# A change to a kernel

A Trainium2 kernel in raw Bass. Each change is traced through the code before it is run; then its result is given, and at the end why.

## The inputs

From the reference program:

~~~python
D_MODEL = 1024
BATCH = 1
SEQ = 1024
DEPTH = 1
DEC_BATCH = 8
DEC_SEQ = 4
PAST_LEN = 4096
PAGE_SIZE = 128
MLA_HEADS = 16
QK_NOPE = 64
QK_ROPE = 32
V_HEAD = 64
Q_LORA = 384
KV_LORA = 256
ROPE_THETA = 10000.0
Q_BLOCK = 128
ATTN_SCALE = (QK_NOPE + QK_ROPE) ** -0.5
SSM_EXPAND = 2
D_INNER = SSM_EXPAND * D_MODEL
SSM_HEADDIM = 64
SSM_HEADS = D_INNER // SSM_HEADDIM
SSM_GROUPS = 4
SSM_STATE = 128
CONV_WIDTH = 4
CONV_DIM = D_INNER + 2 * SSM_GROUPS * SSM_STATE
SSD_CHUNK = 256
D_FF = ((8 * D_MODEL // 3 + 255) // 256) * 256
ALPHA = (2.0 * DEPTH) ** 0.25
BETA = (8.0 * DEPTH) ** -0.25
IN_SPLITS = (Q_LORA, KV_LORA, QK_ROPE, D_INNER, CONV_DIM, SSM_HEADS, 2 * D_MODEL)
IN_OFFSETS = tuple(sum(IN_SPLITS[:i + 1]) for i in range(len(IN_SPLITS) - 1))
D_IN_PROJ = sum(IN_SPLITS)
kernel_name = "hybrid_mla_ssd_gated_deepnorm_step"
~~~

The reference program's inputs, by name, type and shape:

~~~text
x_prompt: float32 [1, 1024, 1024]
x_sample: float32 [8, 4, 1024]
cache_ckv: float32 [1, 320, 128, 256]
cache_kpe: float32 [1, 320, 128, 32]
state_ssm: float32 [1, 8, 32, 64, 128]
state_conv: float32 [1, 8, 3, 3072]
page_table: int32 [8, 32]
w_in: float32 [1, 1024, 7872]
b_gate: float32 [1, 2048]
q_norm_g: float32 [1, 384]
kv_norm_g: float32 [1, 256]
w_uq: float32 [1, 384, 1536]
w_ukv: float32 [1, 256, 2048]
conv_w: float32 [1, 4, 3072]
conv_b: float32 [1, 3072]
dt_bias: float32 [1, 32]
a_log: float32 [1, 32]
d_skip: float32 [1, 32]
ssm_norm_g: float32 [1, 2048]
w_branch_a: float32 [1, 1024, 1024]
w_branch_b: float32 [1, 2048, 1024]
w_out: float32 [1, 1024, 1024]
ln1_g: float32 [1, 1024]
ln1_b: float32 [1, 1024]
w_ffn_gate: float32 [1, 1024, 2816]
w_ffn_up: float32 [1, 1024, 2816]
w_ffn_down: float32 [1, 2816, 1024]
ln2_g: float32 [1, 1024]
ln2_b: float32 [1, 1024]
~~~

## The kernel

This version passes the check below. Parts that the changes do not touch are left out, as marked.

~~~python
from contextlib import ExitStack, contextmanager
import math
import numpy as np
import concourse.bass as bass
from concourse import mybir
F32 = mybir.dt.float32
F32R = mybir.dt.float32r
BF16 = mybir.dt.bfloat16
I32 = mybir.dt.int32
ALU = mybir.AluOpType
ACT = mybir.ActivationFunctionType
AX = mybir.AxisListType.X
P = 128
# ... lines 14 to 22 left out
DI, SH, SP_, SG, SN = 2048, 32, 64, 4, 128
CONV, CW = DI + 2 * SG * SN, 4
# ... lines 25 to 37 left out
        self.sem, self.n, self.loops = sem, 0, []
# ... lines 39 to 43 left out
    def adds(self, by):
        self.n += by
        return by
    def next(self, by=1):
        self.n += by
        return self.value()
# ... lines 50 to 72 left out
LEAD = 6
UNITS = {1: 6, 2: 18, 3: 74, 4: 74, 5: 74, 6: 74}
TOTAL_UNITS = 74 + 6 * 4 + 8 + 6 * (FF // 256)
def constants():
# ... lines 77 to 82 left out
    c = {"ident": np.eye(P), "ones": np.ones((P, P))}
# ... lines 84 to 91 left out
    c["after"] = np.where(at[None, :] <= at[:, None], 0.0, -1e30)
# ... lines 93 to 103 left out
    names = ["ident", "ones", "causal", "causal_s", "same_s", "after", "spread", "eighth", "batch", "newkeys", "fold"]
# ... lines 105 to 114 left out
def build(nc, a, o, stop=99, debug=None):
    sems = {}
    taken = {"yt_full0": ("x_full0", 48), "yt_full1": ("x_full1", 32), "gt_full0": ("st_full", 48),
# ... lines 118 to 132 left out
             "std_ready": ("pre_ready", 36), "inv_done": ("cb_read", 36), "squares_added": ("bf_ready", 2), "tile_read": ("bt_read", 36), "uk_turned": ("norm_rooted", 2), "uk_ready": ("norm_inverted", 2), "lat_ready": ("norm_row", 6),
             "qlat_ready": ("norm_read", 6), "tok_ready": ("prod_ready", 32)}
    def sem(name):
        if name in taken:
            return sem(taken[name][0])
        if name not in sems:
            sems[name] = nc.alloc_semaphore(name)
        return sems[name]
# ... lines 141 to 152 left out
        if debug is not None and name in debug:
# ... lines 154 to 178 left out
    def const(name):
        at, n = where[name]
        return cst[:, at:at + n]
    ident, ones = const("ident"), const("ones")
    V_GATE, V_QN, V_KVN, V_SSM, V_L1G, V_L1B, V_L2G, V_L2B, V_END = 0, 16, 19, 21, 37, 45, 53, 61, 69
    ps = nc.alloc_psum_tensor("ps", [P, 8, 512], F32)
# ... lines 185 to 195 left out
    d_q = scratch("d_q", [HEADS, QH, TOK])
    d_k = scratch("d_k", [HEADS, NOPE, SEQ])
    d_v = scratch("d_v", [HEADS, P, SEQ // P * VH])
    d_kr = scratch("d_kr", [ROPE, TOK])
    d_kvs = scratch("d_kvs", [KL, NS])
    d_small = scratch("d_small", [SH, TOK])
    d_y = scratch("d_y", [DI, TOK])
    d_att = scratch("d_att", [HEADS * VH, TOK])
    d_acum = scratch("d_acum", [SH, TOK])
    d_x = scratch("d_x", [D_MODEL, TOK])
    w_in = a["w_in"][0]
    w_uq, w_ukv = a["w_uq"][0], a["w_ukv"][0]
    w_a, w_b, w_o = a["w_branch_a"][0], a["w_branch_b"][0], a["w_out"][0]
    w_g, w_u, w_d = a["w_ffn_gate"][0], a["w_ffn_up"][0], a["w_ffn_down"][0]
    ar = Arena(floor)
    xst = [ar(f"xst{b}", [P, D_MODEL]) for b in range(4)]
    rows = ar("rows", [V_END, P])
    drow = ar("drow", [DI // P, 2])
    drow2 = ar("drow2", [DI // P, P])
    ar = Arena(floor)
    small = ar("small", [P, TOK])
    cq = ar("cq", [P, 3, TOK])
    ckv = ar("ckv", [P, 2, TOK])
    qn_hi, qn_lo = ar("qn_hi", [P, 3, TOK], F32R), ar("qn_lo", [P, 3, TOK], F32R)
    kn_hi, kn_lo = ar("kn_hi", [P, 2, TOK], F32R), ar("kn_lo", [P, 2, TOK], F32R)
    rope_t = ar("rope_t", [P, 2, TOK])
    sq = ar("sq", [P, 2, TOK])
    rs = ar("rs", [P, 2, TOK])
    tokst = [sq[:, b, 0:KL + ROPE] for b in range(2)]
    qh = [cq[:, 0], cq[:, 1]]
    kvh = [ckv[:, b, 0:SEQ] for b in range(2)]
    rot, qr = rs[:, 1], [rs[:, 0], ar("qr1", [P, TOK])]
    nstat, ninv = ar("nstat", [P, TOK // TS]), ar("ninv", [P, TOK // TS])
    vst = [t.rearrange("p a n -> p (a n)")[:, 0:4 * 512].rearrange("p (h a n) -> p h a n", h=4, n=VH) for t in (cq[:, 0:2], sq[:, :])]
    R2 = P
    SET_USES = 15
    VBANK = (2, 6, 5, 7)
    R0, R1 = NOPE, QH
    low = floor - 2 * 64 * (-(-KT * TOK * 4 // 64))
    HG = SH // SG
    at_conv = floor + 6 * 64 * (-(-TOK * 4 // 64))
    NCONV = CONV // P
    ar = Arena(floor)
    dt_, acs, dte, cdb = (ar(n, [P, 9, SH]) for n in ("dt_", "acs", "dte", "cdb"))
    cdp = ar("cdp", [P, DI // P, NB])
    at_z = ar.at
    dtr = ar("dtr", [SH, TOK])
    act_ = ar("act_", [SH, TOK])
    hb = ar("hb", [P, 2, SH])
    da, sp_u, sp_z, sp_w, sp_p = (ar(n, [P, 9, SH]) for n in ("da", "sp_u", "sp_z", "sp_w", "sp_p"))
    assert ar.at <= at_conv
    ar = Arena(at_conv)
    at_st = ar.at
    st = ar("st", [CW + 1 + NB * (CW - 1), CONV])
    at_cw = ar.at
    cw = ar("cw", [P, NCONV, CW + 1 + NB * (CW - 1)])
    xraw = [ar(f"xraw{b}", [P, CW - 1 + TOK]) for b in range(2)]
    xs7 = [ar(f"xs7{b}", [P, NB, CW - 1 + NT]) for b in range(2)]
    at_cv = ar.at
    cv = [ar(f"cv{b}", [P, TOK]) for b in range(2)]
    at_so = ar.at
    so = [ar(f"so{b}", [P, TOK]) for b in range(2)]
    at_ccol = ar.at
    ccol = ar("ccol", [P, NCONV, (NB + 1) * (CW - 1)])
    at_crow = ar.at
    crow = ar("crow", [(NB + 1) * (CW - 1), CONV])
    at_xo = ar.at
    xo = ar("xo", [P, 4, TOK])
    SETS, NEWS = 3, 4
    s_x, s_b, s_c, s_a = {}, {}, {}, {}
    def load_set(l, n):
        s_x[l], s_b[l], s_c[l] = ar(f"s_x{l}", [P, 4, n]), ar(f"s_b{l}", [P, n]), ar(f"s_c{l}", [P, n])
        s_a[l] = ar(f"s_a{l}", [P, HG, n])
    ar = Arena(at_z)
    zo = [ar(f"zo{b}", [P, TOK]) for b in range(2)]
    load_set(0, P)
# ... lines 272 to 277 stand in the diff
    s_e[0], s_g[0] = ar("s_e0", [P, HG, P]), ar("s_g0", [P, HG, P])
    s_xd[0], s_xe[0] = ar("s_xd0", [P, HG, SP_]), ar("s_xe0", [P, HG, SP_])
    assert ar.at <= at_cw
    ar = Arena(at_cw)
    s_g[1], s_xd[1] = ar("s_g1", [P, HG, P]), ar("s_xd1", [P, HG, SP_])
    s_y[0], s_y[1] = ar("s_y0", [P, 4, P]), ar("s_y1", [P, 4, P])
    assert ar.at <= at_cv
    ar = Arena(at_cv)
    s_e[1] = ar("s_e1", [P, HG, P])
    s_u = [ar(f"s_u{b}", [2 * NS, 2 * P]) for b in range(2)]
    UPD = ((0, 2, 0), (NS, 6, 0), (0, 2, P), (NS, 6, P))
    assert ar.at <= at_so
    ar = Arena(at_so)
    s_new = [ar(f"s_new{b}", [P, 4, P]) for b in range(NEWS)]
    assert ar.at <= at_ccol
    ar = Arena(at_ccol)
    s_xe[1] = ar("s_xe1", [P, HG, SP_])
    assert ar.at <= at_crow
    ar = Arena(at_crow)
    s_in = [ar(f"s_in{b}", [P, 4, P]) for b in range(NEWS)]
    s_it = ar("s_it", [P, 4, P])
    stout = ar("stout", [P, 4, P])
    assert ar.at <= at_xo
    ar = Arena(at_xo)
    load_set(1, P)
    load_set(2, P)
    state = ar("state", [P, HG, SP_])
    ar = Arena(low)
    QG = NB * HEADS
    HT = HEADS * NT
    kvb = [ar("kvb0", [P, NPG, KL]), None]
    kpb = [ar("kpb0", [P, NPG, ROPE]), None]
    at_wkv = ar.at
    wkv = ar("wkv", [P, 2, HEADS * P])
    at_kvt = ar.at
    kvt = ar("kvt", [P, 2, NPG, P])
    kpt = ar("kpt", [P, NPG // 4, P])
    qall = ar("qall", [P, NB, 3, HT])
    kns = ar("kns", [P, 2, NS])
    krs = ar("krs", [P, NS])
    kts = ar("kts", [P, KL])
    pgi, pgf = ar("pgi", [P, NB], I32), ar("pgf", [P, 2, NB])
    pgx = ar("pgx", [P, 2, NB], mybir.dt.uint32)
    qcur = [ar(f"qcur{b}", [P, 6, HT]) for b in range(2)]
    mx5, rowsum5 = ar("mx5", [P, 5]), ar("rowsum5", [P, 5])
    mrow, nrow, nshift, nmax, total, ri_ = (ar(n, [P, 1]) for n in ("mrow", "nrow", "nshift", "nmax", "total", "ri_"))
    snew = ar("snew", [HT, NS])
    at_g = ar.at
    kvb[1], kpb[1] = ar("kvb1", [P, NPG, KL]), ar("kpb1", [P, NPG, ROPE])
    NBK = NPG // 2
    prb = ar("prb", [P, NBK + 1, P])
    at_prt = ar.at + 704
    ar = Arena(at_prt)
    prt = ar("prt", [P, NBK + 1, P])
    oseq = ar("oseq", [P, NB, KL])
    ar = Arena(at_kvt)
    olat = ar("olat", [P, 2, HEADS, NS])
    oats = ar("oats", [P, HEADS // 2, NS])
    qb, kb, vb = [], [], []
    ar = Arena(low)
    for pp in range(2):
        qk = ar if pp else Arena(base)
        qb.append([qk(f"qb{pp}{h}", [QH, SEQ]) for h in range(2)])
        kb.append([qk(f"kb{pp}{h}", [QH, SEQ]) for h in range(2)])
        if pp == 1:
# ... lines 343 to 349 stand in the diff
    qps = ar("qps", [ROPE, HEADS, NS])
    assert ar.at <= at_kvt + 2 * NPG * P * 4
    ar = Arena(at_g)
    pr = [[ar(f"pr{G}{i}", [P, (4 * G + 4 - i // 2) * P]) for i in range(8)] for G in range(2)]
    ptb = [[ar(f"ptb{slot}{h}", [P, 512]) for h in range(2)] for slot in range(2)]
    att = ar("att", [P, SEQ])
    rowmax, negmax, rowsum, rowinv = (ar(n, [P, 16]) for n in ("rowmax", "negmax", "rowsum", "rowinv"))
    NQ = SEQ // P
    ar = Arena(low)
    yt = [ar(f"yt{b}", [P, TOK]) for b in range(2)]
    gt = [ar(f"gt{b}", [P, TOK]) for b in range(2)]
    yz = ar("yz", [P, 4, TOK])
    assert ar.at <= at_wkv
    ahi, alo = ar("ahi", [P, KT, TOK], F32R), ar("alo", [P, KT, TOK], F32R)
    mm = ar("mm", [P, KT, TOK])
    assert ar.at >= at_g
    assert ar.at + 3 * TOK * 4 <= at_prt
    srow, sq2, murow, rsrow = ar("srow", [P, TOK]), ar("sq2", [P, 2, TOK]), ar("murow", [P, TOK]), ar("rsrow", [P, TOK])
    stat, inv = ar("stat", [P, TOK // TS]), ar("inv", [P, TOK // TS])
    at_part = ar.at
    part, gnorm = ar("part", [P, TOK]), [rsrow, ar("gnorm1", [P, TOK])]
    ar = Arena(low)
    fhi, flo = ar("fhi", [P, 4, TOK], F32R), ar("flo", [P, 4, TOK], F32R)
    ar = Arena(at_part)
    gain, offset = ar("gain", [P, D_MODEL]), ar("offset", [P, D_MODEL])
    moments, halves = ar("moments", [P, 9, 2]), ar("halves", [P, 9, 2, 6])
    deviation, factor = ar("deviation", [P, 9]), ar("factor", [P, 9])
    sq4 = [sq2[:, 0], sq2[:, 1], srow[:, :], murow[:, :]]
    fg = [sq2[:, 0], sq2[:, 1]]
    ff = [srow, rsrow]
    ytok = [Arena(low + 34048 + b * 4096)(f"ytok{b}", [P, D_MODEL]) for b in range(9)]
# ... lines 381 to 387 stand in the diff
    def step_of(g, c):
        return 9 * g + c, (9 * g + c) % 2, (8 * g + c) % SETS if c < 8 else SETS, P if c < 8 else NS
    block = nc.Block()
    o_ckv = [o["ckv_prompt"][0, 0], o["ckv_sample"][0].rearrange("b t c -> (b t) c")]
    o_kpe = [o["kpe_prompt"][0, 0], o["kpe_sample"][0].rearrange("b t c -> (b t) c")]
    ctx = ExitStack()
    ctx.enter_context(block)
    @block.sync
    def _(sp):
        k = Counts()
        for name, by in credit.items():
            sp.sem_inc(sem(name), by)
        first = where["ones"][0] + where["ones"][1]
        sp.dma_start(cst[:, 0:first], a["table"][:, 0:first]).then_inc(sem("ident_full"), 16)
        unit = [0]
        def weights(pieces):
            s = unit[0] % RAW
            if unit[0] >= RAW:
                sp.wait_ge(sem("unit_split"), k["unit_split"].next())
            for view, src in pieces:
                sp.dma_start(view(raw[:, s]), src).then_inc(sem(f"raw_full{s}"), k[f"raw_full{s}"].adds(16))
            unit[0] += 1
        def columns(n):
            return lambda r: r.rearrange("p (k n) -> p k n", n=n)
        def tile_of(w, col, n=P):
            return w[:, bass.ds(col, n)].rearrange("(k p) n -> p k n", p=P)
        def x_tile(t):
            src = a["x_prompt"][0, t * P:(t + 1) * P, :] if t < 8 else a["x_sample"].rearrange("b t d -> (b t) d")
            sp.dma_start(xst[t % 4][0:src.shape[0], :], src).then_inc(sem(f"x_full{t % 4}"), k[f"x_full{t % 4}"].adds(16))
        weights([(columns(P), tile_of(w_in, C_KV))])
        for t in range(3):
            x_tile(t)
        weights([(columns(P), tile_of(w_in, C_KV + P))])
        x_tile(3)
        for name, at, n in (("b_gate", V_GATE, 16), ("q_norm_g", V_QN, 3), ("kv_norm_g", V_KVN, 2),
                            ("ssm_norm_g", V_SSM, 16), ("ln1_g", V_L1G, 8), ("ln1_b", V_L1B, 8),
                            ("ln2_g", V_L2G, 8), ("ln2_b", V_L2B, 8)):
            sp.dma_start(rows[at:at + n, :], a[name][0].rearrange("(n p) -> n p", p=P)).then_inc(sem("rows_full"), 16)
        sp.dma_start(drow[:, :], a["d_skip"][0].rearrange("(n p) -> n p", p=2)).then_inc(sem("rows_full"), 16)
        for t in range(4, 9):
            sp.wait_ge(sem("x_turned"), k["x_turned"].next())
            x_tile(t)
        def small_unit():
            def part(j):
                return lambda r: r.rearrange("p (k n) -> p k n", n=P)[:, :, 32 * j:32 * j + 32]
            weights([(part(0), tile_of(w_in, C_DT, 32)), (part(1), tile_of(w_in, C_DT, 32)),
                     (part(2), tile_of(w_in, C_PE, 32))] +
                    [(lambda r, h=h: part(3)(r)[:, :, 16 * h:16 * h + 16], tile_of(w_in, C_PE + 16 * (1 - h), 16)) for h in range(2)])
        for j in range(3):
            weights([(columns(P), tile_of(w_in, C_Q + j * P))])
        small_unit()
        sp.dma_start(cst[:, first:], a["table"][:, first:]).then_inc(sem("cst_full"), 16)
        for j, (r0, r1) in enumerate(((0, R1), (R0, R2))):
            sp.dma_start(rope_t[r0:r1, j, :], a["rope"][j, r0:r1, :]).then_inc(sem("rope_full"), k["rope_full"].adds(16))
        with looped(sp, 2, {k["unit_split"]: 4} | {k[f"raw_full{s}"]: 16 for s in range(RAW)}) as i:
            for j in range(4):
                weights([(lambda r: r[:, 0:3 * 2 * QH].rearrange("p (k n) -> p k n", k=3),
                          tile_of(w_uq, (i * 4 + j) * 2 * QH, 2 * QH))])
        unit[0] += 4
        for j in range(4):
            weights([(columns(512), tile_of(w_ukv, j * 512, 512))])
        if stop < 3:
            return
        sp.wait_ge(sem("unit_done"), 14)
        sp.dma_start(st[0:CW, :], a["conv_w"][0]).then_inc(sem("st_full"), 16)
        sp.dma_start(st[CW:CW + 1, :], a["conv_b"]).then_inc(sem("st_full"), 16)
        sp.dma_start(st[CW + 1:, :], a["state_conv"][0].rearrange("b t c -> (b t) c")).then_inc(sem("st_full"), 16)
        def unit_of(n):
            if n < NCONV:
                weights([(columns(P), tile_of(w_in, C_XBC + (n + DI // P) % NCONV * P))])
            else:
                weights([(columns(P), tile_of(w_in, (C_Z if n < NCONV + 16 else C_G - DI) + (n - NCONV) * P))])
        for n in range(6):
            unit_of(n)
        sp.wait_ge(sem("so_stored0"), 2 * 16)
        sp.wait_ge(sem("stored"), 48)
# ... lines 464 to 470 left out
        def step(g, c):
# ... lines 472 to 478 left out
            for dst, src in ((s_x[l][:, :, 0:n], d_xbc[bass.ds(g * 512, 512), at].rearrange("(j p) n -> p j n", p=P)),
                             (s_b[l][:, 0:n], d_xbc[bass.ds(g * P + DI, P), at]),
                             (s_c[l][:, 0:n], d_xbc[bass.ds(g * P + DI + SG * SN, P), at]),
                             (s_a[l][:, :, 0:n], d_acum[bass.ds(g * HG, HG), at].partition_broadcast(P))):
                sp.dma_start(dst, src).then_inc(sem(f"step_full{l}"), k[f"step_full{l}"].adds(16))
        def old_state(g, q):
            if 8 * g + q >= NEWS:
                sp.wait_ge(sem("new_out"), 8 * g + q - NEWS + 1)
# ... lines 487 to 505 left out
        for i in range(LEAD):
# ... lines 507 to 509 left out
        for g in range(SG):
            for c in range(8):
# ... lines 512 to 517 left out
                elif g < SG - 1:
# ... lines 519 to 566 left out
                sp.wait_ge(sem("s_ready"), k["s_ready"].next(16))
# ... lines 568 to 586 left out
        sp.wait_ge(sem("s_ready"), k["s_ready"].next(16))
# ... lines 588 to 635 left out
    def _(pool):
# ... lines 637 to 708 left out
        for i in range(LEAD):
# ... lines 710 to 712 left out
        for g in range(SG):
# ... lines 714 to 717 left out
            for q in range(8):
                if third_with(g, q):
                    third()
                if q == 5 and g < SG - 1:
# ... lines 722 to 742 left out
        pool.wait_ge(sem("s_ready"), HEADS * NQ)
# ... lines 744 to 755 left out
    def _(pe):
# ... lines 757 to 763 left out
        def turn_x(t):
# ... lines 765 to 767 left out
            for j in range(KT):
                last = pe.transpose(x_banks(t)[:, j], xst[t % 4][0:n, j * P:(j + 1) * P], ident[0:n, 0:n])
# ... lines 770 to 794 left out
        pe.transpose(ps[:, 6, 0:V_END], rows[:, :], ident[0:V_END, 0:V_END])
        pe.wait_ge(sem("drow_wide"), 1)
        pe.transpose(ps[:, 6, 128:144], drow2[:, :], ident[0:16, 0:16]).then_inc(sem("vecs_turned"), 1)
# ... lines 798 to 834 left out
        def norm_rows(c):
# ... lines 836 to 839 left out
            for t in range(CH // TS):
                at = c * (CH // TS) + t
                last = pe.matmul(ps[:, 7 - c % 2, t * TS:(t + 1) * TS], ninv[0:TS, at:at + 1].broadcast_to([TS, P]), ident[0:TS, 0:TS],
# ... lines 843 to 859 left out
        def key_tile(i):
# ... lines 861 to 867 left out
            for j in range(2):
                pe.transpose(ps[0:n, 6 + i % 2, j * P:(j + 1) * P], ckv[:, j, i * P:i * P + n], ident[:, :])
            last = pe.transpose(ps[0:n, 6 + i % 2, KL:KL + ROPE], small[R0:R1, i * P:i * P + n], ident[R0:R1, R0:R1])
# ... lines 871 to 904 left out
        for v in range(2):
            for j in range(NCONV // 2):
                n = CW + 1 + NB * (CW - 1)
                last = pe.transpose(ps[:, 6 + v, j * n:(j + 1) * n], st[:, (v * 12 + j) * P:(v * 12 + j + 1) * P],
                                    ident[0:n, 0:n])
# ... lines 910 to 916 left out
        for i in range(9):
            n = P if i < 8 else NS
            last = pe.transpose(ps[0:n, 6, i * SH:(i + 1) * SH], dtr[:, i * P:i * P + n], ident[0:SH, 0:SH])
# ... lines 920 to 923 left out
        pe.matmul(ps[:, 7, 0:256], const("causal"), flat(da), start=True, stop=True)
        pe.matmul(ps[0:NS, 7, 256:288], const("causal_s")[0:NS], da[0:NS, 8], start=True, stop=True)
        pe.matmul(ps[:, 6, 0:256], ones, flat(da), start=True, stop=True)
        last = pe.matmul(ps[0:NS, 6, 256:288], const("same_s")[0:NS], da[0:NS, 8], start=True, stop=True)
# ... lines 928 to 930 left out
        for i in range(8):
            last = pe.matmul(ps[0:SH, 7 - i // 4, i % 4 * P:(i % 4 + 1) * P], da[:, i, :], const("causal"), start=True, stop=True)
# ... lines 933 to 935 left out
        last = pe.matmul(ps[0:SH, 7, 0:NS], da[0:NS, 8, :], const("causal_s")[0:NS], start=True, stop=True)
# ... lines 937 to 939 left out
        spread = const("spread")
# ... lines 941 to 949 left out
        def third():
# ... lines 951 to 956 left out
            if t >= LEAD - 1:
# ... lines 958 to 967 left out
        def ssm_pre(g, c):
# ... lines 969 to 976 left out
            for j in range(4):
                pe.transpose(ps[0:n, XT, j * P:(j + 1) * P], s_x[l][:, j, 0:n], ident)
            pe.transpose(ps[0:n, BC, 0:P], s_b[l][:, 0:n], ident)
            pe.matmul(ps[0:n, BC, P:P + n], s_b[l][:, 0:n], s_c[l][:, 0:n], start=True, stop=True).then_inc(sem("pre_ready"), k["pre_ready"].adds(1))
        def ssm_main(g, c):
# ... lines 982 to 985 left out
            elif g:
                pe.wait_ge(sem("new_out"), k["new_out"].next())
# ... lines 988 to 1000 left out
        def old_state(q):
            pe.wait_ge(sem(f"si_full{q % NEWS}"), k[f"si_full{q % NEWS}"].next(16))
            for j in range(4):
                last = pe.transpose(ps[:, IT, j * P:(j + 1) * P], s_in[q % NEWS][:, j], ident)
            last.then_inc(sem("it_turned"), k["it_turned"].adds(1))
        def ssm_samples(g):
            _, b, _, _ = step_of(g, 8)
            pe.wait_ge(sem("state_ready"), k["state_ready"].next())
            for j in range(4):
                last = pe.transpose(ps[:, PR, j * P:(j + 1) * P], state[:, 2 * j:2 * j + 2].rearrange("p h q -> p (h q)"), ident)
# ... lines 1011 to 1020 left out
            for q in range(NB):
# ... lines 1022 to 1033 left out
                if q:
                    pe.wait_ge(sem("new_out"), k["new_out"].next())
# ... lines 1036 to 1041 left out
                if q == 5 and g < SG - 1:
                    ssm_pre(g + 1, 0)
        def turn_conv_rows(i):
# ... lines 1045 to 1049 left out
            for j in range(4):
                last = pe.transpose(ps[0:(NB + 1) * (CW - 1), 6 + i % 2, j * P:(j + 1) * P], ccol[:, i * 4 + j, :], ident)
            last.then_inc(sem("crow_turned"), k["crow_turned"].adds(1))
        for i in range(LEAD):
            if i == 3:
                ssm_pre(0, 0)
            elif i == LEAD - 1:
# ... lines 1057 to 1062 left out
        for g in range(SG):
# ... lines 1064 to 1066 left out
                ssm_main(g, c)
                third()
            ssm_samples(g)
        if stop < 5:
            return
        for b in range(2):
            pe.wait_ge(sem(f"third_free{b}"), k[f"third_free{b}"].next())
        pe.wait_ge(sem("xd_ready"), k["xd_ready"].next())
        pe.wait_ge(sem("kr_full"), k["kr_full"].next(96))
        pe.wait_ge(sem("bf_ready"), k["bf_ready"].next(2))
        k["head_full1"].n = 32
        def scores(pp, G, i, first=False):
            q, h, b = 4 * G + 3 - i // 2, i % 2, i % 2
            if G == 0 and i == 0 and not first:
                pe.wait_ge(sem(f"head_full{pp}"), k[f"head_full{pp}"].next(96))
            first_bank = 2 * b + (i // 2 % 2 if G == 0 else 0)
            pe.wait_ge(sem(f"s_read{b}"), k[f"s_read{b}"].held() - (1 if G == 0 and i >= 2 else 0))
            length = (q + 1) * P
            for c in range(0, length, 512):
                w = min(512, length - c)
                pe.matmul(ps[:, first_bank + c // 512, 0:w], qb[pp][h][:, q * P:(q + 1) * P], kb[pp][h][:, c:c + w], start=True, stop=True)
            at = q * P
            last = pe.matmul(ps[:, first_bank + at // 512, at % 512:at % 512 + P], ident_b[:, :], after_b[:, :], start=False, stop=True,
                             skip_group_check=True)
            last.then_inc(sem("s_ready"), k["s_ready"].adds(1))
        def turn_probs(G, kb_):
            c0 = max(kb_ - 4 * G, 0)
            if kb_ >= 4 * G:
                pe.wait_ge(sem("n_ready"), k["n_ready"].next(2))
            for h in range(2):
                pe.wait_ge(sem(f"pt_read{h}"), k[f"pt_read{h}"].held())
                for c in range(c0, 4):
                    last = pe.transpose(ps[:, 4 + h, c * P:(c + 1) * P], pr[G][2 * (3 - c) + h][:, kb_ * P:(kb_ + 1) * P], ident)
                last.then_inc(sem(f"t_ready{h}"), k[f"t_ready{h}"].adds(1))
        def weigh(pp, G, kb_):
            c0 = max(kb_ - 4 * G, 0)
            first = kb_ == 4 * G + 3
            if first:
                pe.wait_ge(sem(f"o_read{G}"), k[f"o_read{G}"].held())
            for h in range(2):
                last = pe.matmul(ps[64 * h:64 * h + 64, 6 + G, c0 * P:512], vb[pp][h][:, kb_, :], ptb[kb_ % 2][h][:, c0 * P:512],
                                 start=first, stop=kb_ == 0, skip_group_check=True)
            if kb_ == 0:
                last.then_inc(sem("o_ready"), k["o_ready"].adds(1))
        def later_rows(pp, final=False):
            for i in range(8):
                scores(pp, 1, i)
                if i % 2 == 0:
                    turn_probs(0, 3 - i // 2)
                    if i:
                        weigh(pp, 0, 4 - i // 2)
                    elif not final:
                        weigh(1 - pp, 1, 0)
        def earlier_rows(pp, more=True):
            for i in range(8):
                if more:
                    scores(1 - pp, 0, i)
                turn_probs(1, 7 - i)
                if not more and stop >= 6:
                    turn_key_weights(i)
                if i:
                    weigh(pp, 1, 8 - i)
                else:
                    weigh(pp, 0, 0)
        def turn_key_weights(i):
            if i == 0:
                pe.wait_ge(sem("late_full"), k["late_full"].next(96))
                for b in range(2):
                    pe.wait_ge(sem(f"s_read{b}"), k[f"s_read{b}"].same())
            if i >= 4:
                pe.wait_ge(sem("uk_ready"), k["uk_ready"].next())
            for h in range(2 * i, 2 * i + 2):
                for j in range(2):
                    last = pe.transpose(ps[0:NOPE, i % 4, (h % 2 * 2 + j) * P:(h % 2 * 2 + j + 1) * P], wkv[:, j, h * P:h * P + NOPE], ident)
            last.then_inc(sem("uk_turned"), k["uk_turned"].adds(1))
        per_two = {k["s_ready"]: 32, k["n_ready"]: 32, k["o_ready"]: 4} | pairs(k, {"head_full": 96, "s_read": 16, "pt_read": 24,
                   "t_ready": 24, "o_read": 2})
        for i in range(8):
            scores(0, 0, i, True)
        pe.wait_ge(sem("head_full0"), k["head_full0"].next(32))
        pe.wait_ge(sem("bt_read"), k["bt_read"].next())
        pe.wait_ge(sem("cb_read"), k["cb_read"].next())
        pe.wait_ge(sem("y_out"), k["y_out"].next())
        pe.wait_ge(sem("new_out"), k["new_out"].next())
        later_rows(0, True)
        with looped(pe, HEADS // 4 - 1, per_two):
            earlier_rows(0)
            later_rows(1)
            earlier_rows(1)
            later_rows(0)
        earlier_rows(0)
        later_rows(1)
        earlier_rows(1, False)
        for h in range(2):
            pe.wait_ge(sem(f"pt_read{h}"), k[f"pt_read{h}"].same())
        weigh(1, 1, 0)
        if stop < 6:
            return
        pe.wait_ge(sem("uk_ready"), k["uk_ready"].next(4))
        for j in range(2):
            for h in range(HEADS):
                last = pe.matmul(ps[:, j, h * NS:(h + 1) * NS], ukt[:, h, j * P:(j + 1) * P], qs[:, h, :], start=True, stop=True)
        last.then_inc(sem("lat_ready"), k["lat_ready"].adds(1))
        for b in range(2):
            pe.wait_ge(sem(f"pt_read{b}"), k[f"pt_read{b}"].same())
            pe.wait_ge(sem(f"o_read{b}"), k[f"o_read{b}"].same())
        def turn_keys(b, i, first=False):
            if i < 2 or i == 2 + NBK // 2 * 2:
                h = 0 if i == 0 else 1
                if i < 2:
                    pe.wait_ge(sem(f"kv_full{b}{h}"), k[f"kv_full{b}{h}"].next(32))
            if not first or i >= 3:
                pe.wait_ge(sem(f"keys_read{(i + 1) % 2}"), k[f"keys_read{(i + 1) % 2}"].next())
            for r in range(4):
                if i < 2:
                    src = kpb[b][:, 16 * i + 4 * r:16 * i + 4 * r + 4, :].rearrange("p r c -> p (r c)")
                else:
                    g, j = divmod(i - 2, 2)
                    src = kvb[b][:, 8 * r + 4 * (g % 2) + g // 2, j * P:(j + 1) * P]
                last = pe.transpose(ps[:, 4 + i % 3, r * P:(r + 1) * P], src, ident)
            last.then_inc(sem("keys_turned4"), k["keys_turned4"].adds(1))
        def key_scores(b):
            half = lambda c, s: ps[64 * s:64 * s + 64, c, :]
            pe.wait_ge(sem("cur_ready"), k["cur_ready"].next(5))
            for c in range(4):
                pe.wait_ge(sem("keys_read0"), k["keys_read0"].value(5 - 2 * c))
                pe.wait_ge(sem("keys_read1"), k["keys_read1"].value(4 - 2 * c))
                for r in range(4 if c == 0 else 0):
                    for s in range(2):
                        for bank in range(4):
                            rows_ = slice(32 * bank, 32 * bank + 32)
                            pe.matmul(half(bank, s)[:, r * P:(r + 1) * P], qcur[b][rows_, 2 + bank, :], kpt[rows_, 2 * r + s, :],
                                      start=r == 0, stop=False, skip_group_check=True)
                for j in range(2):
                    for s in range(2):
                        g = 2 * c + s
                        last = pe.matmul(half(c, s), qcur[b][:, j, :], kvt[:, j, 4 * g:4 * g + 4, :].rearrange("p r n -> p (r n)"),
                                         start=False, stop=j == 1, skip_group_check=True)
                last.then_inc(sem("scores_ready"), k["scores_ready"].adds(1))
                if c == 0:
                    pe.wait_ge(sem("olat_read"), k["olat_read"].held())
                    for j in range(2):
                        pe.matmul(ps[0:HT, 7, KL:KL + NS], qcur[b][:, j, :], kns[:, j, :], start=j == 0, stop=False)
                    pe.matmul(ps[0:HT, 7, KL:KL + NS], qcur[b][:, 2, :], krs[:, :], start=False, stop=True).then_inc(sem("new_ready"), k["new_ready"].adds(1))
        def turn_weights(c):
            pe.wait_ge(sem("probs_ready"), k["probs_ready"].next())
            blocks = range(4 * c, 4 * c + 4) if c < 4 else (NBK,)
            for i in blocks:
                at = ps[:, c, (i % 4) * P:(i % 4 + 1) * P] if c < 4 else ps[:, 7, 384:512]
                last = pe.transpose(at, prb[:, i, :], ident)
            last.then_inc(sem("weights_turned"), k["weights_turned"].adds(1))
        def values(b, r):
            if r == 0:
                pe.wait_ge(sem("weights_read1"), k["weights_read1"].next(3))
                pe.wait_ge(sem("weights_read0"), k["weights_read0"].next(2))
            for c in range(4):
                for s in range(2):
                    last = pe.matmul(ps[64 * s:64 * s + 64, 7, 0:KL], prt[:, 4 * c + r, 64 * s:64 * s + 64], kvb[b][:, 8 * r + 4 * s + c, :],
                                     start=r == c == 0, stop=r == c == 3 and s == 1)
            if r % 2:
                last.then_inc(sem("kv_used"), k["kv_used"].adds(1))
            if r == 3:
                pe.matmul(ps[0:64, 7, 0:KL], prt[:, NBK, 0:64], kts[:, :], start=False, stop=True)
                pe.matmul(ps[:, 7, KL:KL + 5], const("fold"), rowsum5[:, :], start=True, stop=True,
# ... lines 1231 to 1254 left out
        for q in range(NB):
            for j in range(2):
                last = pe.matmul(ps[:, 2 + j, q * HT:(q + 1) * HT], oseq[:, q, j * P:(j + 1) * P], const("fold")[:, 0:HT], start=True, stop=True)
# ... lines 1258 to 1276 left out
        def group_rows(c0, c1):
            for c in range(c0, c1):
# ... lines 1279 to 1282 left out
                for t in range(CH // TS):
                    at = c * (CH // TS) + t
                    last = pe.matmul(ps[:, 7 - c % 2, t * TS:(t + 1) * TS], inv[0:TS, at:at + 1].broadcast_to([TS, P]), ident[0:TS, 0:TS],
# ... lines 1286 to 1342 left out
        def spread(c):
            pe.wait_ge(sem("inverted"), k["inverted"].next())
            for t in range(CH // TS):
                at = c * (CH // TS) + t
                last = pe.matmul(ps[:, 7, t * TS:(t + 1) * TS], inv[0:TS, at:at + 1].broadcast_to([TS, P]), ident[0:TS, 0:TS], start=True, stop=True)
# ... lines 1348 to 1396 left out
        def sum_onto(i):
            n = P if i < 8 else NS
            at, bank = slice(i * P, i * P + n), (6, 0, 2, 4)[i % 4]
            for e in range(KT):
                last = pe.matmul(ps[0:n, bank + e // 4, e % 4 * P:(e % 4 + 1) * P], mm[:, e, at], ident, start=False, stop=e % 4 == 3)
# ... lines 1402 to 1417 left out
    def _(act):
# ... lines 1419 to 1574 left out
        def ssm_samples(g):
# ... lines 1576 to 1579 left out
            for q in range(NB):
# ... lines 1581 to 1584 left out
                act.wait_ge(sem("new_out"), k["new_out"].next())
                act.dma_start(rows_(o["ssm_sample"][0, q]), s_new[q % NEWS][:, :, :]).then_inc(sem(f"new_stored{q % NEWS}"), k[f"new_stored{q % NEWS}"].adds(16))
                if q == 5 and g < SG - 1:
                    ssm_exps(g + 1, 0)
            y_store(g, 8)
        for i in range(LEAD):
# ... lines 1591 to 1593 left out
        for g in range(SG):
# ... lines 1595 to 1712 left out
        for g in range(4):
# ... lines 1714 to 1723 left out
            act.activation(stat[0:TS, :], ps[0:TS, 6, CH:CH + TOK // TS], ACT.Sqrt, bias=epsc[0:TS, 1:2],
                           scale=1.0 / (DI // SG)).then_inc(sem("rooted"), k["rooted"].adds(1))
# ... lines 1726 to 1804 left out
    def _(dve):
# ... lines 1806 to 1995 left out
            elif n == 18:
                dve.wait_ge(sem("x_stored"), k["x_stored"].next(16))
                whole_x(1)
        if stop < 4:
            return
        def ssm_prep(g, c):
            _, b, l, n = step_of(g, c)
            wide = lambda t, m: t[0:n, c, g * HG:(g + 1) * HG].unsqueeze(2).broadcast_to([n, HG, m])
            dve.wait_ge(sem(f"step_full{l}"), k[f"step_full{l}"].next(64))
            dve.tensor_tensor(s_g[b][0:n, :, 0:n], s_a[l][0:n, :, 0:n], wide(acs, n), ALU.subtract).then_inc(sem("dm_ready"), k["dm_ready"].adds(1))
            dve.wait_ge(sem("pre_ready"), k["pre_ready"].next())
            xt = ps[0:n, 3, :].rearrange("p (h q) -> p h q", q=SP_)
            dve.tensor_tensor(s_xd[b][0:n], xt, wide(dt_, SP_), ALU.mult).then_inc(sem("xd_ready"), k["xd_ready"].adds(1))
            dve.wait_ge(sem("bt_read"), k["bt_read"].next())
            dve.tensor_tensor(s_cb[b][0:n, 0:n], ps[0:n, 4, P:P + n],
                              (const("causal") if n == P else const("causal_s"))[0:n, :], ALU.mult).then_inc(sem("cb_read"), k["cb_read"].adds(1))
        def ssm_decays(g, c):
            _, b, l, n = step_of(g, c)
            if c:
                dve.wait_ge(sem("e_ready"), k["e_ready"].next())
                dve.tensor_tensor(s_e[b][:, :, 0:n], s_e[b][:, :, 0:n], s_c[l][:, 0:n].unsqueeze(1).broadcast_to([P, HG, n]),
                                  ALU.mult).then_inc(sem("ec_ready"), k["ec_ready"].adds(1))
            dve.wait_ge(sem("cb_read"), k["cb_read"].same())
            dve.wait_ge(sem("exp_ready"), k["exp_ready"].next())
            dve.tensor_tensor(s_g[b][0:n, :, 0:n], s_g[b][0:n, :, 0:n],
                              s_cb[b][0:n, 0:n].unsqueeze(1).broadcast_to([n, HG, n]), ALU.mult).then_inc(sem("g_ready"), k["g_ready"].adds(1))
        def ssm_y(g, c):
            _, b, l, n = step_of(g, c)
            dve.wait_ge(sem(f"y_stored{b}"), k[f"y_stored{b}"].held(16))
            for j in range(4):
                last = dve.scalar_tensor_tensor(out=s_y[b][:, j, 0:n], in0=s_x[l][:, j, 0:n], scalar=dskip[:, g * 4 + j:g * 4 + j + 1],
                                                in1=ps[:, 5, j * n:(j + 1) * n], op0=ALU.mult, op1=ALU.add)
            last.then_inc(sem("y_out"), k["y_out"].adds(1))
        def ssm_state(g, c):
            if c:
                dve.wait_ge(sem("state_read"), k["state_read"].next())
                dve.tensor_tensor(state[:, :, :], state[:, :, :], cdb[:, c, g * HG:(g + 1) * HG].unsqueeze(2).broadcast_to([P, HG, SP_]), ALU.mult).then_inc(step.sem, step.adds(1))
                dve.wait_ge(step.sem, step.same())
            dve.wait_ge(sem("prod_ready"), k["prod_ready"].next())
            prod = ps[:, 6, :].rearrange("p (h q) -> p h q", q=SP_)
            if c:
                dve.tensor_tensor(state[:, :, :], state[:, :, :], prod, ALU.add).then_inc(sem("state_ready"), k["state_ready"].adds(1))
            else:
                dve.tensor_copy(state[:, :, :], prod).then_inc(sem("state_ready"), k["state_ready"].adds(1))
        def sample_rows(g, q):
            _, b, _, _ = step_of(g, 8)
            for r in range(2):
                last = dve.tensor_scalar(s_u[q % 2][NS * r:NS * r + NS, :].rearrange("p (a n) -> p a n", a=2),
                                         s_xe[b][0:NS].rearrange("p (a r h) q -> p r a (h q)", a=2, r=2)[:, r],
                                         const("batch")[0:NS, q:q + 1], None, ALU.mult)
            last.then_inc(sem("u_ready"), k["u_ready"].adds(1))
        def ssm_samples(g):
            dve.wait_ge(sem("end_turned"), k["end_turned"].next())
            if g == 0:
                dve.wait_ge(sem("stored"), 80)
            dve.wait_ge(sem("st_stored"), k["st_stored"].held(16))
            dve.tensor_copy(stout[:, :, :], ps[:, 6, :].rearrange("p (j n) -> p j n", n=P)).then_inc(sem("end_read"), k["end_read"].adds(1))
            dve.wait_ge(sem("xe_ready"), k["xe_ready"].next(9))
            for q in range(2):
                sample_rows(g, q)
            for q in range(NB):
                l = q % NEWS
                dve.wait_ge(sem("upd_ready"), k["upd_ready"].next())
                dve.wait_ge(sem(f"new_stored{l}"), k[f"new_stored{l}"].held(16))
                for j in range(4):
                    last = dve.scalar_tensor_tensor(
                        out=s_new[l][:, j], in0=s_in[l][:, j], in1=ps[:, UPD[j][1], UPD[j][2]:UPD[j][2] + P], op0=ALU.mult, op1=ALU.add,
                        scalar=cdp[:, g * 4 + j, q:q + 1])
                last.then_inc(sem("new_out"), k["new_out"].adds(1))
                if q < NB - 2:
                    sample_rows(g, q + 2)
                if q == 5 and g < SG - 1:
                    ssm_prep(g + 1, 0)
                    ssm_decays(g + 1, 0)
            dve.wait_ge(sem("off_done"), k["off_done"].next(8))
            ssm_y(g, 8)
# ... lines 2072 to 2077 stand in the diff
            conv_rows(i)
        ssm_decays(0, 0)
        for i in range(2, 6):
            conv_rows(i)
        for g in range(SG):
            for c in range(8):
                ssm_prep(g, c + 1)
                ssm_decays(g, c + 1)
                dve.wait_ge(sem("y_ready"), k["y_ready"].next())
                ssm_y(g, c)
                ssm_state(g, c)
            ssm_samples(g)
# ... lines 2090 to 2097 stand in the diff
            dve.wait_ge(sem("pages_full"), k["pages_full"].next(16 * NB))
            dve.tensor_copy(pgf[:, 0], pgi[:, :]).then_inc(step.sem, step.adds(1))
            dve.wait_ge(step.sem, step.same())
            dve.tensor_scalar(pgf[:, 0], pgf[:, 0], 8.0, const("eighth"), ALU.mult, ALU.add).then_inc(step.sem, step.adds(1))
            dve.wait_ge(step.sem, step.same())
            dve.tensor_scalar(pgf[:, 1], pgf[:, 0], 1.0, None, ALU.add).then_inc(step.sem, step.adds(1))
            dve.wait_ge(step.sem, step.same())
            dve.tensor_copy(pgx[:, :, :], pgf[:, :, :]).then_inc(sem("index_ready"), k["index_ready"].adds(1))
        def row_max(G, i):
            n = G * 8 + i
            length = (4 * G + 4 - i // 2) * P
            first_bank = 2 * (i % 2) + (i // 2 % 2 if G == 0 else 0)
            src = ps[:, first_bank:first_bank + 2, :].rearrange("p a n -> p (a n)")[:, 0:length] if G else ps[:, first_bank, 0:length]
            dve.wait_ge(sem("s_ready"), k["s_ready"].next())
            dve.tensor_reduce(negmax[:, n:n + 1], src, AX, ALU.max, negate=True).then_inc(sem("m_ready"), k["m_ready"].adds(1))
        def row_inverse(G, i):
            n = G * 8 + i
            dve.wait_ge(sem(f"s_read{i % 2}"), k[f"s_read{i % 2}"].next())
            dve.reciprocal(rowinv[:, n:n + 1], rowsum[:, n:n + 1]).then_inc(sem("inv_ready"), k["inv_ready"].adds(1))
        def turned(G, kb_):
            c0 = max(kb_ - 4 * G, 0)
            dve.wait_ge(sem("t_ready0"), k["t_ready0"].next())
            dve.tensor_copy(ptb[kb_ % 2][0][:, c0 * P:512], ps[:, 4, c0 * P:512]).then_inc(sem("pt_read0"), k["pt_read0"].adds(1))
        def later_rows():
            for i in range(8):
                row_max(1, i)
                row_inverse(*((1, i - 1) if i else (0, 7)))
                if i % 2 == 0:
                    turned(0, 3 - i // 2)
        def earlier_rows(more=True):
            for i in range(8):
                if more:
                    row_max(0, i)
                if more or i == 0:
                    row_inverse(*((0, i - 1) if i else (1, 7)))
                turned(1, 7 - i)
        for i in range(8):
            row_max(0, i)
            if i:
                row_inverse(0, i - 1)
        later_rows()
        page_rows()
        with looped(dve, HEADS // 4 - 1, {k["s_ready"]: 32, k["m_ready"]: 32, k["inv_ready"]: 32, k["t_ready0"]: 24,
                                          k["pt_read0"]: 24} | pairs(k, {"s_read": 16})):
            earlier_rows()
            later_rows()
            earlier_rows()
            later_rows()
        earlier_rows()
        later_rows()
        earlier_rows(False)
        if stop < 6:
            return
        dve.wait_ge(sem("late_full"), k["late_full"].next(96))
        for b in range(2):
            dve.memset(qcur[b][:, 2:6, :], 0.0).then_inc(step.sem, step.adds(1))
        dve.memset(mx5[:, :], -1e30).then_inc(step.sem, step.adds(1))
        dve.memset(rowsum5[:, :], 0.0).then_inc(step.sem, step.adds(1))
        dve.wait_ge(sem("prompt_over"), 1)
        dve.memset(prb[:, NBK, :], 0.0).then_inc(step.sem, step.adds(1))
        dve.wait_ge(step.sem, step.same())
        for r in range(4):
            dve.tensor_copy(qall[32 * r:32 * r + 32, :, 2, :].rearrange("p b (h t) -> p b h t", t=NT),
                            qps[:, :, :].rearrange("p h (b t) -> p b h t", t=NT)).then_inc(step.sem, step.adds(1))
        dve.wait_ge(step.sem, step.same())
        dve.wait_ge(sem("qlat_ready"), k["qlat_ready"].next(2))
        def queries(b, q):
            for r in range(4):
                at = slice(32 * r, 32 * r + 32)
                dve.tensor_copy(qcur[b][at, 2 + r, :], qall[at, bass.ds(q, 1), 2, :].rearrange("p b n -> p (b n)")).then_inc(sem("cur_ready"), k["cur_ready"].adds(1))
            dve.tensor_copy(qcur[b][:, 0:2, :].rearrange("p a n -> p (a n)"),
                            qall[:, bass.ds(q, 1), 0:2, :].rearrange("p b a n -> p (b a n)")).then_inc(sem("cur_ready"), k["cur_ready"].adds(1))
        def keys_out(i):
            k["keys_turned4"].n += 1
            dve.wait_ge(sem("keys_turned4"), k["keys_turned4"].next())
            dst = kpt[:, 4:8, :] if i == 1 else kvt[:, 1, 2 * i - 6:2 * i - 2, :]
# ... lines 2174 to 2178 left out
        def sequence(b, q, more):
# ... lines 2180 to 2182 left out
            dve.tensor_tensor(snew[:, :], ps[0:HT, 7, KL:KL + NS], const("newkeys")[0:HT, bass.ds(q * NS, NS)], ALU.add).then_inc(step.sem, step.adds(1))
# ... lines 2184 to 2477 left out
~~~

## The check

Each version is built for the chip and then run in the instruction-level simulator with its race detector on. The run must end, and the outputs must be finite and agree with the reference within bounds. A version can fail by a data race, a semaphore race, a deadlock, NaN or inf, wrong values, a read of memory that it has not written, or a refusal by the build. The simulator fills memory that was never written with NaN and refuses most reads of bytes that still belong to an earlier tile.

## Change 1, to the kernel above

~~~diff
--- before.py
+++ after.py
@@ -272,6 +272,7 @@
     load_set(SETS, NS)
     s_bt = [ar(f"s_bt{b}", [P, P]) for b in range(2)]
     s_cb = [ar(f"s_cb{b}", [P, P]) for b in range(2)]
+    ident_b, after_b = ar("ident_b", [P, P], BF16), ar("after_b", [P, P], BF16)
     assert ar.at <= at_conv
     s_e, s_g, s_xd, s_xe, s_y = {}, {}, {}, {}, {}
     ar = Arena(at_st)
@@ -343,7 +344,6 @@
             assert ar.at <= at_wkv
             ar = Arena(at_kvt)
         vb.append([ar(f"vb{pp}{h}", [P, SEQ // P, VH]) for h in range(2)])
-    ident_b, after_b = ar("ident_b", [P, P], BF16), ar("after_b", [P, P], BF16)
     assert ar.at <= floor
     ukt = ar("ukt", [NOPE, HEADS, KL])
     qs = ar("qs", [NOPE, HEADS, NS])
@@ -381,7 +381,7 @@
     sqb = yz[:, :, :].rearrange("p a n -> p (a n)")[:, 0:KT * CH].rearrange("p (e n) -> p e n", n=CH)
     NF = FF // 256
     def third_with(g, q):
-        return g < SG - 1 or q < 8 - LEAD
+        return g < SG - 1 or q in (4, 7)
     def bank_of(t):
         bank = (0, 1, 2, 5, 7, 1)[t] if t < LEAD else t % 2
         return bank, f"third_free{min(bank, 2)}"
@@ -2072,6 +2072,8 @@
         def conv_rows(i):
             dve.wait_ge(sem("crow_turned"), k["crow_turned"].next())
             dve.tensor_copy(crow[:, i * 512:(i + 1) * 512], ps[0:27, 6 + i % 2, :]).then_inc(sem("crow_ready"), k["crow_ready"].adds(1))
+        dve.tensor_copy(ident_b[:, :], ident).then_inc(sem("bf_ready"), k["bf_ready"].adds(1))
+        dve.tensor_copy(after_b[:, :], const("after")).then_inc(sem("bf_ready"), k["bf_ready"].adds(1))
         dve.wait_ge(sem("prep_read"), k["prep_read"].next(3))
         ssm_prep(0, 0)
         for i in range(2):
@@ -2090,8 +2092,6 @@
         if stop < 5:
             return
         dve.wait_ge(sem("unit_done"), 74)
-        dve.tensor_copy(ident_b[:, :], ident).then_inc(sem("bf_ready"), k["bf_ready"].adds(1))
-        dve.tensor_copy(after_b[:, :], const("after")).then_inc(sem("bf_ready"), k["bf_ready"].adds(1))
         def page_rows():
             dve.memset(krs[:, :], 0.0).then_inc(sem("pads_ready"), k["pads_ready"].adds(1))
             dve.memset(kts[:, :], 0.0).then_inc(sem("pads_ready"), k["pads_ready"].adds(1))
~~~

### Trace

1. The diff, in order.
 - Hunk 1 allocates `ident_b` and `after_b` (BF16, 256 bytes each) after `s_cb` in the `at_z` arena.
 - Hunk 2 removes them from the arena behind `vb1`, so `ukt`, `qs` and `qps` slide down 512 bytes.
 - Hunk 3 changes `third_with` for g = 3 from q in 0, 1 to q in 4, 7.
 - Hunk 4 puts the two DVE copies, each adding one to `bf_ready`, before the `prep_read` wait.
 - Hunk 5 removes those copies from behind `unit_done` 74.

2. Does the new arena fit? TOK = 1056, so one row is 4224 bytes. `at_z` = floor + 4·1152 + 512 = floor+5120, and `at_conv` = floor + 6·4224 = floor+25344, leaving 20224 bytes. The sum is `zo` 8448, set 0 2048+512+512+4096 = 7168, set 3 512+128+128+1024 = 1792, `s_bt` 1024, `s_cb` 1024: 19456. Adding 512 gives 19968, so the assert holds with 256 bytes spare. The tiles occupy floor+24576 to floor+25088.

3. Is anything in the SSD phase written over them? `dtr`, `act_`, `hb` and five 1152-byte tiles end at `at_z`+14464. The `at_st`, `at_cw` and `at_xo` arenas begin at or after floor+25344. `zo` and set 0 lie below. Nothing printed touches the range.

4. Do the values survive attention? low = floor − 67584. `kvb0` 32768, `kpb0` 4096 and `wkv` 16384 put `at_kvt` at floor−14336. `kvt` ends at floor+18432 and `kpt` at floor+22528. `qall` takes 8·3·64·4 = 6144 bytes to floor+28672, so it covers the new tiles. `kns` and everything allocated after it lie higher.

5. Can `qall` be written while `ident_b` is still read? The reader is the last matmul of `scores`, which carries `last.then_inc(sem("s_ready"), ...)`. DVE waits `s_ready` in every `row_max`, including those of the final `later_rows()`, and only afterwards writes `qall[..., 2, :]`. The other part, 0:2, comes from the latent product, issued on PE after all scores and announced by `lat_ready`. The Trainium skill's TensorE page states that matmuls complete in program order, so that completion covers the score reads.

6. Where do the shifted tiles land? `vb1` ends at floor−10240. `ukt` now runs to floor+6144, `qs` to floor+8192, `qps` to floor+10240. The limit is floor+18432, and the new tiles begin at floor+24576, so even the late loads of `qs` and `qps` miss them. `kvt` overlays `ukt`, but `turn_keys` follows the `ukt` matmuls on PE and its readers wait `keys_turned4`. The first new byte of `ukt` is the old `ident_b` place, which is no longer read there.

7. Who used floor+24576 before the copy? `small` ends at 4224, `cq` at 16896, `ckv` at 25344. The copies land in `ckv[:, 1]`, columns 864 to 991, which `kvh[1]` also names. Could a kv head store or a `key_tile` read still be open? The copies sit behind DVE's conv tiles and the printed `x_stored` wait, but the lines that reuse or store `kvh` are left out. This stays the open spot; no printed line shows an unordered access.

8. Has `const("after")` arrived? It comes with the second table DMA and `cst_full`. The copy no longer follows `prep_read` or `unit_done`. DVE's earlier waits are left out. PE's `causal` matmuls in the preparation use the same DMA, and DVE's conv stage comes after that issue. Unproven, yet no printed line contradicts it.

9. Does `bf_ready` still count right? It gains 1 + 1, and PE waits `next(2)` before its first score. `squares_added` reuses the semaphore from 2 upward, much later, and the total is unchanged. Both copies are DVE SBUF to SBUF casts with [128,128] shapes, which is legal. No neighbouring DVE instruction reads their result.

10. Does the third-unit count balance? Thirds are 6 lead, 64 in the chunk loop, and 24 + 2 in the samples: 96 before and after. For g = 3 the q = 5 prework is guarded by `g < SG - 1`, so q 4 and 7 do not meet it. Pool calls the shared `third_with`; PE's call is in left-out lines. The final `third_free` waits and `unit_done` 74 still follow the last unit at q = 7, so attention waits for it. Banks remain t % 2, i.e. 0 and 1, while `UPD` uses 2 and 6.

11. Could the later units block SP? SP's interleaving of weights with old-state loads is left out. The unit order is unchanged and only two thirds move later; no cycle appears in the printed lines.

12. Weighing: space, lifetime and counts close. The riskiest new access is the early write into the old `ckv` bytes, whose closing wait is unseen; the later overlay by `qall` closes with the `s_ready` waits in `row_max`. The forecast is a pass, with a data race as the main alternative.

Verdict before the run: it passes the check (chance of passing: 73 in 100).

### Result

The version failed with a data race.

~~~text
PsumBankConflict: PSUM bank conflict (core 0): DVE READ(ps) and the earlier PE WRITE(ps) both use PSUM bank 2, partitions 0-31, and nothing orders them: the earlier instruction is PE instruction #6711 and engine DVE is only synchronized with PE instructions through #6707.
Prior Instruction I-9320 :  PE Matmult out=[dt.float32@ps_set+1408:[[4096, 128], [1, 128]]] in=[dt.bfloat16@after_b_121_set:[[128, 128], [1, 128]], dt.bfloat16@ident_b_120_set:[[128, 128], [1, 128]]] start_tensor_calc=False stop_tensor_calc=True tile_size=(128, 128) tile_position=(0, 0)  update:S[s_ready]++1
Current Instruction I-19297 : DVE TensorScalarPtr wait:S[v_stored1]>=160 out=[dt.float32@s_new3_136_set:[[512, 128], [1, 128]]] in=[dt.float32@s_in3_141_set:[[512, 128], [1, 128]], dt.float32@cdp_84_set+103:[[128, 128], [1, 1]], dt.float32@ps_set+1024:[[4096, 128], [1, 128]]] op0=AluOpType.mult reverse0=False op1=AluOpType.add reverse1=False apply_transpose=False is_tensor_scalar_addr=False is_scalar_tensor_tensor=True is_tensor_tensor_scan=False negate_second_output=False 
~~~

## Trying a fix

PE wrote `ps_set+1408`, which is bank 2, column 384: the `after_b` matmul of `scores(0, 0, 1, True)`. DVE reads `ps_set+1024`, bank 2, column 0, as `UPD[0]` into `s_new3`. Before the scores PE waits on `new_out` for every sample update but the last, so this is g = 3, q = 7. Before the change, the `bf_ready` copies followed `ssm_samples(3)` on DVE, so PE's wait for both also covered that last read. Hunks 4 and 5 moved them ahead of it. PE's own last `new_out` wait stands behind the eight first scores, too late for bank 2. The repair puts that existing wait before the first score. The early copies stay. The `y_out` wait can remain: bank 5 is first rewritten in `later_rows`.

~~~diff
--- before.py
+++ after.py
@@ -1075,4 +1075,5 @@
         pe.wait_ge(sem("kr_full"), k["kr_full"].next(96))
         pe.wait_ge(sem("bf_ready"), k["bf_ready"].next(2))
+        pe.wait_ge(sem("new_out"), k["new_out"].next())
         k["head_full1"].n = 32
         def scores(pp, G, i, first=False):
@@ -1148,5 +1149,4 @@
         pe.wait_ge(sem("cb_read"), k["cb_read"].next())
         pe.wait_ge(sem("y_out"), k["y_out"].next())
-        pe.wait_ge(sem("new_out"), k["new_out"].next())
         later_rows(0, True)
         with looped(pe, HEADS // 4 - 1, per_two):
~~~

The last `new_out` increment follows all four reads of q = 7, so PE cannot write bank 2 before them. Counts and space are unchanged. DVE's last update needs nothing from the scores, so no cycle arises. Banks 0, 1 and 3 keep their `third_free` and `xd_ready` waits, and DVE still precedes the probabilities through `m_ready`. A second ordering once supplied by late `bf_ready` in left-out lines is the remaining risk. Chance of passing: 85 in 100.

The patched version passed the check.

The pass confirms that the moved wait removes the reported conflict; the patched version was not run on a chip. It cures the fault and keeps all five hunks, though the unit shift was not tested alone. Score 0 writes bank 0, so the wait could stand just before score 1; its overlap with the last update is given up. The forecast's remarks on `third_free` and `m_ready` rest on left-out lines.

## Why change 1 failed

The deciding rule is on the Trainium skill's PSUM page: two engines that use the same bank and quadrant need an ordering, whichever columns they touch. Before the change, DVE's program order and the two `bf_ready` increments supplied it; the count itself never did. On a chip, overlap raises `PSUM_COLLISION` with wrong reads, and an early write replaces the products. No chip run was made.

The trace in hindsight. The gap is in step 9, whose count is right: "Does `bf_ready` still count right?" It checked the total of 2 and never asked what else had finished when the count was reached. Step 10 noted "while `UPD` uses 2 and 6" but compared those banks only with the thirds, not with the scores. Its words on `third_free` and `unit_done` 74, "so attention waits for it", hold for the last third unit but say nothing of the sample products; the printed `unit_done` wait belongs to DVE.

Printed code was enough to raise the question. `scores` gives banks 0, 2, 1, 3 for i = 0, 1, 2, 3, the failing version's last `pe.wait_ge(sem("new_out"), ...)` stands after that loop, and `last.then_inc(sem("new_out"), ...)` is attached to the last of the four reads of each update, behind both bank-2 reads. The lines that signal `third_free` and `kr_full` are left out; the message shows that neither wait supplied the order.

Step 12 was wrong to call the write into the old `ckv` bytes the riskiest access. Steps 7 and 8 left `ckv` and `cst_full` open; the patched version, with the same early copies, passed and so reported neither. The byte sums in steps 2 to 6 recount correctly. The words of step 4, "everything allocated after it lie higher", hold only within that arena: `olat` and `oats` lie lower, and `alo` runs from floor to floor+33792 and covers the new tiles too. The writers of `alo` are left out, and the patched version passed.

To carry over. When a signalling instruction is moved earlier on its engine, list every access that it was moved ahead of and that the waiter had been ordered behind through it. Check that each one that conflicts with what the waiter then reads or writes, in PSUM by bank and quadrant or in SBUF by bytes, has another ordering; an unchanged semaphore total shows nothing about this.
